# A change to a kernel

A Trainium2 kernel in raw Bass. Each change is traced through the code before it is run; then its result is given, and at the end why.

## The inputs

From the reference program:

~~~python
D_MODEL = 2048
BATCH = 1
SEQ = 256
DEPTH = 1
DEC_BATCH = 8
DEC_SEQ = 4
PAST_LEN = 2048
PAGE_SIZE = 128
D_A = D_MODEL
H_A = 8
DH_A = D_A // H_A
D_B = D_MODEL
G_B = 8
CHUNK = 128
CONV_W = 4
EPS = 1e-6
COLUMN_SPLITS = (("q", D_A), ("k", D_A), ("v", D_A), ("o", D_A), ("za", D_A),
                 ("ig", H_A), ("fg", H_A),
                 ("u", D_B), ("vb", D_B), ("zb", D_B),
                 ("ga", D_MODEL), ("gb", D_MODEL))
kernel_name = "hybrid_mlstm_gmlp_gated_decode_step"
_drawn_inputs = setup_inputs
def setup_inputs(seed: int = 0) -> dict:
    key = jax.random.key(seed)
    ks = jax.random.split(key, 24)
    f32 = jnp.float32
    nrm = lambda k, s, sc: (jax.random.normal(k, s, f32) * sc)
    n_cols = _n_cols()
    return {
        "x_prompt": nrm(ks[0], (BATCH, SEQ, D_MODEL), 1.0),
        "x_sample": nrm(ks[1], (DEC_BATCH, DEC_SEQ, D_MODEL), 1.0),
        "state_mlstm_C": nrm(ks[2], (DEC_BATCH, H_A, DH_A, DH_A), DH_A ** -0.5),
        "state_mlstm_n": nrm(ks[3], (DEC_BATCH, H_A, DH_A), DH_A ** -0.5),
        "state_mlstm_m": nrm(ks[4], (DEC_BATCH, H_A), 1.0),
        "state_conv_qk": nrm(ks[5], (DEC_BATCH, CONV_W - 1, 2 * D_A), 1.0),
        "g_pre": 1.0 + nrm(ks[6], (D_MODEL,), 0.05),
        "w_in": nrm(ks[7], (D_MODEL, n_cols), D_MODEL ** -0.5),
        "b_ig": nrm(ks[8], (H_A,), 0.1),
        "b_fg": jnp.linspace(3.0, 6.0, H_A, dtype=f32) + nrm(ks[9], (H_A,), 0.1),
        "w_conv": nrm(ks[10], (CONV_W, 2 * D_A), CONV_W ** -0.5),
        "b_conv": nrm(ks[11], (2 * D_A,), 0.02),
        "g_head": 1.0 + nrm(ks[12], (H_A, DH_A), 0.05),
        "ln_g": 1.0 + nrm(ks[13], (D_B,), 0.05),
        "ln_b": nrm(ks[14], (D_B,), 0.02),
        "w_s": nrm(ks[15], (G_B, CHUNK, CHUNK), 0.5 * CHUNK ** -0.5),
        "b_s": 1.0 + nrm(ks[16], (G_B, CHUNK), 0.1),
        "w_pa": nrm(ks[17], (D_A, D_MODEL), D_A ** -0.5),
        "w_pb": nrm(ks[18], (D_B, D_MODEL), D_B ** -0.5),
        "w_out": nrm(ks[19], (D_MODEL, D_MODEL), D_MODEL ** -0.5),
        "g_post": 1.0 + nrm(ks[20], (D_MODEL,), 0.05),
    }
def setup_inputs(seed=0):
    import zlib
    import numpy as np
    out = dict(_drawn_inputs(seed))
    spreads = {}
    factors = {'g_head': 3.454, 'ln_b': 2.792}
    for name, (base, spread) in spreads.items():
        noise = np.random.default_rng([zlib.crc32(name.encode()), seed]).standard_normal(out[name].shape)
        drawn = base * np.exp(spread * noise) if base else spread * noise
        out[name] = __import__('jax').numpy.asarray(drawn.astype(out[name].dtype))
    for name, factor in factors.items():
        out[name] = (out[name] * factor).astype(out[name].dtype)
    return out
~~~

## The kernel

This version passes the check below. Parts that the changes do not touch are left out, as marked.

~~~python
import concourse.bass as bass
from concourse import mybir
F32 = mybir.dt.float32
F32R = mybir.dt.float32r
ALU = mybir.AluOpType
ACT = mybir.ActivationFunctionType
ds = bass.ds
P = 128
D = 2048
KT = D // P
HEADS, DH = 8, 256
GROUPS = 8
TP, NB, TS = 256, 8, 4
S = NB * TS
T = TP + S
PW = 256
# ... lines 17 to 36 left out
V0, G0, MB0, H0, MA0, O0 = 0, 8, 24, 40, 80, 96
V_USE, G_USE, MB_USE, H_USE, MA_USE, O_USE = (0, 0), (4, 4), (12, 12), (20, 20), (44, 36), (52, 44)
PAIRS = 104
class Steps:
    def __init__(self, eng, sem, before=0):
        self.eng, self.sem, self.before, self.n = eng, sem, before, 0
    def __call__(self, ins):
        self.n += 1
        ins.then_inc(self.sem, 1)
        self.eng.wait_ge(self.sem, self.before + self.n)
def build(nc, x_prompt, x_sample, state_C, state_n, state_m, state_conv, g_pre, w_in, b_ig, b_fg,
# ... lines 48 to 51 left out
    class Area:
        def __init__(self, start):
            self.at = start
        def __call__(self, name, shape, dt=F32):
            n = 4
            for s in shape[1:]:
                n *= s
            t = nc.alloc_sbuf_tensor_at(name, shape, dt, offset=self.at)
            self.at += (n + 31) // 32 * 32
            assert self.at <= limit, (name, self.at, limit)
            return t
    fixed = Area(base)
# ... lines 64 to 68 left out
    ident = fixed("ident", [P, P])
# ... lines 70 to 75 left out
    rstd = fixed("rstd", [P, 3])
    stat = fixed("stat", [P, 3])
    xpart = fixed("xpart", [P, 3])
    gq = fixed("gq", [P, 3, 96])
    nb = fixed("nb", [P, T + S], F32R)
# ... lines 81 to 88 stand in the diff
    yh = y_("yh", [P, KT, T], F32R)
    yl = y_("yl", [P, KT, T], F32R)
    phase = y_.at
    a = Area(phase)
# ... lines 93 to 139 left out
    gdx = g("gdx", [P, HEADS, NB])
    gmn = g("gmn", [HEADS, 1 + NB])
# ... lines 142 to 155 stand in the diff
    scb = a("scb", [P, 2, S])
# ... lines 157 to 162 stand in the diff
    vz = a("vz", [P, 2, T])
    og = a("og", [P, 2, T])
    tg = og
# ... lines 166 to 172 stand in the diff
    hst = a("hst", [P, 4, S])
    bcrow = a("bcrow", [P, T + S], F32R)
# ... lines 175 to 177 left out
    f3 = a("f3", [P, 3])
    a = Area(after_part)
    tm = a("tm", [P, 2, T])
    sm = a("sm", [P, 2, T])
# ... lines 182 to 195 left out
    ps = nc.alloc_psum_tensor("ps", [P, 8, 512], F32)
    def sem(name):
        return nc.alloc_semaphore(name)
    raw_landed = [sem(f"raw_landed{c}") for c in range(CHUNKS)]
    hi_ready, lo_ready, chunk_done = sem("hi_ready"), sem("lo_ready"), sem("chunk_done")
    slot_free = [sem("slot0_free"), sem("slot1_free")]
    x_in, par_in, gin, w_sp_in, ln_in = ([sem(f"x_in{t}") for t in range(3)], sem("par_in"), sem("gin"),
                                         sem("w_sp_in"), sem("ln_in"))
    x_norm_a, x_in_rest, x_sum = sem("x_norm_a"), sem("x_in_rest"), sem("x_sum")
    ws_row, wsb_mm, wsb_set, n_step = sem("ws_row"), sem("wsb_mm"), sem("wsb_set"), sem("n_step")
    n_turn, n_rows, tt_set = sem("n_turn"), sem("n_rows"), sem("tt_set")
    gw_zero, g_in, table_in = sem("gw_zero"), sem("g_in"), sem("table_in")
    consts, const_v, par_t, par_set = sem("consts"), sem("const_v"), sem("par_t"), sem("par_set")
    x_sq, x_var, x_rstd, x_norm, x_t, x_hi, x_lo = (sem(n) for n in (
        "x_sq", "x_var", "x_rstd", "x_norm", "x_t", "x_hi", "x_lo"))
    vf_set, tok_t, tok_ev = sem("vf_set"), sem("tok_t"), sem("tok_ev")
    of_set, otok_t, otok_ev = sem("of_set"), sem("otok_t"), sem("otok_ev")
    gw_hi, gw_lo, g_mm, g_dve, g_act_in, g_act = (sem(n) for n in (
        "gw_hi", "gw_lo", "g_mm", "g_dve", "g_act_in", "g_act"))
    g_rows, g_t, g_set, ws_t, ws_set, v_var, v_rstd, m_out = (sem(n) for n in (
        "g_rows", "g_t", "g_set", "ws_t", "ws_set", "v_var", "v_rstd", "m_out"))
    gb_in, pool_step = sem("gb_in"), sem("pool_step")
    vn_step, vn_ready, sp_mm, sp_used, yg_ready, yg_hi, vr_out, yg_lo = (sem(n) for n in (
        "vn_step", "vn_ready", "sp_mm", "sp_used", "yg_ready", "yg_hi", "vr_out", "yg_lo"))
    ma_sum, ma_hi, ma_lo = sem("ma_sum"), sem("ma_hi"), sem("ma_lo")
    h_const = sem("h_const")
    hst_in, c_in = sem("hst_in"), [sem("c_in0"), sem("c_in1")]
    hist_t, hist_set, bc_row, bc_mm, w_arg, w_exp = (sem(n) for n in (
        "hist_t", "hist_set", "bc_row", "bc_mm", "w_arg", "w_exp"))
    q_ev, k_ev, v_ev, conv_step, silu_q, silu_k, qm_set = (sem(n) for n in (
        "q_ev", "k_ev", "v_ev", "conv_step", "silu_q", "silu_k", "qm_set"))
    ct_t, ct_ev, s_mm, p_set, cn_set, cn_t, cst_ev = (sem(n) for n in (
        "ct_t", "ct_ev", "s_mm", "p_set", "cn_set", "cn_t", "cst_ev"))
    kt_t, kt_ev, kvs_t, kvs_ev, vt_t, vt_ev, num_mm, den_step, r_set, sq_set, var_set, rs_set, f_set = (
        sem(n) for n in ("kt_t", "kt_ev", "kvs_t", "kvs_ev", "vt_t", "vt_ev", "num_mm", "den_step", "r_set",
                         "sq_set", "var_set", "rs_set", "f_set"))
    h_set, ht_t, z_set, gate_set, yf_set, ya_hi, cp_mm, cp_ev, nn_ev, vm_set, cs_mm, cs_ev = (
        sem(n) for n in ("h_set", "ht_t", "z_set", "gate_set", "yf_set", "ya_hi", "cp_mm", "cp_ev",
                         "nn_ev", "vm_set", "cs_mm", "cs_ev"))
# ... lines 235 to 240 stand in the diff
    def chunked(w):
        return w.rearrange("(c k p) n -> c p k n", k=CK, p=P)
    w_in_v, w_pa_v, w_pb_v, w_out_v = (chunked(w) for w in (w_in, w_pa, w_pb, w_out))
# ... lines 244 to 246 left out
    Cs_out = C_s.rearrange("b h (p v) k -> p b h (v k)", p=P)
# ... lines 248 to 250 left out
    conv_s_v = conv_s.rearrange("b r (s n) -> (b r) s n", s=2)
    block = nc.Block()
# ... lines 253 to 274 stand in the diff
        with sp.Fori(0, GROUPS) as i:
            load_pair(G0 + 2 * i, w_in_v, COL_U + PW * i)
            load_pair(G0 + 1 + 2 * i, w_in_v, COL_ZB + PW * i)
        with sp.Fori(0, 8) as i:
            load_pair(MB0 + 2 * i, w_in_v, COL_GB + PW * i)
# ... lines 280 to 286 stand in the diff
        for i in range(2):
            load_pair(O0 + i, w_out_v, PW * i)
        sp.wait_ge(chunk_done, 4 * O0)
        sp.dma_start(gpost[:], g_post.partition_broadcast(P)).then_inc(g_post_in, 16)
        with sp.Fori(2, 8) as i:
            load_pair(O0 + i, w_out_v, PW * i)
        sp.dma_start(xres[:, 0:2, :], xp_v).then_inc(x_again, 16)
        sp.dma_start(xres[0:S, 2, :], xs_v).then_inc(x_again, 16)
        y_rows = (y_prompt[0, 0:P, :], y_prompt[0, P:TP, :], y_sample.rearrange("b t d -> (b t) d"))
        for k, (n, t, cols) in enumerate(Y_PARTS):
            sp.wait_ge(y_set, k + 1)
            sp.dma_start(y_rows[t][:, cols], otok[0:n, t, cols]).then_inc(y_out, 16)
        sp.wait_ge(y_out, 16 * len(Y_PARTS))
    @block.tensor
    def _(pe):
        def chunk(pair, c, slot, free, mh_, ml_, pieces=None):
            pe.wait_ge(lo_ready, 4 * pair + (c + 1))
            if c == 0 and free is not None:
                pe.wait_ge(slot_free[slot], free)
# ... lines 306 to 370 left out
        def turn_v(s, pair, reused=True):
# ... lines 372 to 380 left out
        def v_body(i, first=False, second=False):
            for s in range(2):
                for c in range(CHUNKS):
# ... lines 384 to 389 left out
                    if c == 1 and not (first and s == 0):
# ... lines 391 to 394 left out
                        if not (first or second):
                            pe.wait_ge(g_set, 1)
# ... lines 397 to 404 left out
        v_body(0, first=True)
# ... lines 406 to 408 left out
        def g_body(i, first=False):
# ... lines 410 to 429 left out
        g_body(0, first=True)
        with pe.Fori(1, GROUPS) as i:
            g_body(i)
        with pe.Fori(0, 8) as i:
            for c in range(CHUNKS):
                chunk(MB0 + 2 * i, c, 0, MB_USE[0] + i, xh, xl)
            pe.wait_ge(yg_lo, GROUPS)
# ... lines 437 to 462 stand in the diff
            if b >= 3:
                pe.wait_ge(cs_ev, 8 * h + b - 2)
            for vh in range(2):
                last = nc.tensor.matmul(ps[:, NEW_BANK[b % 3], DH * vh:DH * vh + DH],
                                        vm[:, b % 4, vh::2], kst[:], start=True, stop=True)
            last.then_inc(cs_mm, 1)
        with pe.Fori(0, HEADS) as h:
            for c in range(CHUNKS):
                chunk(H0 + 5 * h, c, 0, H_USE[0] + 3 * h, xh, xl)
                if c == 2:
                    pe.wait_ge(bc_row, h + 1)
                    pe.wait_ge(hi_ready, 4 * (H0 + 1) + 1 + 20 * h)
                    nc.tensor.matmul(ps[:, X5, 0:T + S], ones8h[:], bcrow[:], start=True, stop=True
                                     ).then_inc(bc_mm, 1)
            for c in range(CHUNKS):
                chunk(H0 + 1 + 5 * h, c, 1, H_USE[1] + 2 * h, xh, xl)
                if c == 0:
                    pe.wait_ge(ws_row, h + 1)
                    nc.tensor.matmul(ps[:, X4, 0:T], ones8h[:], bcrow[:, 0:T], start=True, stop=True
                                     ).then_inc(wsb_mm, 1)
            pe.wait_ge(wsb_set, h + 1)
            for c in range(CHUNKS):
# ... lines 485 to 491 stand in the diff
                    pe.wait_ge(silu_k, 3 * h + 3)
                    pe.wait_ge(w_arg, h + 1)
# ... lines 494 to 509 left out
                if c == 3:
                    pe.wait_ge(kt_ev, h + 1)
                    pe.wait_ge(kv4_set, 2 * h + 2)
                    for j in range(2):
                        pe.transpose(ps[:, X5, P * j:P * j + P], kv4[:, 0, j, :], ident[:])
                        last = pe.transpose(ps[:, X5, DH + P * j:DH + P * j + P],
# ... lines 516 to 522 stand in the diff
                    inter(h, 7)
                    pe.wait_ge(v_ev, h + 1)
                    pe.wait_ge(st_lo, h + 1)
# ... lines 526 to 530 left out
                    pe.wait_ge(slot_free[1], H_USE[1] + 2 + 2 * h)
                    for b in range(2):
                        new_state(h, b)
# ... lines 534 to 544 stand in the diff
                if c == 2:
                    for b in range(4, 6):
                        new_state(h, b)
                if c == 3:
# ... lines 549 to 556 left out
                    pe.wait_ge(cs_ev, 8 * h + 6)
# ... lines 558 to 562 left out
        with pe.Fori(0, 8) as i:
            for c in range(CHUNKS):
                chunk(MA0 + 2 * i, c, 0, MA_USE[0] + i, xh, xl)
            pe.wait_ge(cs_ev, 8 * HEADS)
# ... lines 567 to 569 left out
        def turn_o(s, pair, reused=True):
            pe.wait_ge(of_set, pair + 1)
            if reused:
                pe.wait_ge(otok_ev, pair - 1)
            turn(4 + 2 * s, vf_o[:, s], 0)
            turn(4 + 2 * s, vf_o[:, s], 1).then_inc(otok_t, 1)
        def o_body(i, first=False, second=False):
# ... lines 577 to 590 left out
        o_body(0, first=True)
# ... lines 592 to 596 left out
    def _(act):
        def split_hi(pair, c, first=False):
# ... lines 599 to 619 left out
        split_hi(0, 0, first=True)
# ... lines 621 to 637 left out
        nc.scalar.activation(wg2[:, :, 0:8], wg[:, :, 0:8], ACT.Copy).then_inc(gw_hi, 1)
        nc.scalar.activation(wg2[:, :, 32:40], wg[:, :, 8:16], ACT.Copy).then_inc(gw_hi, 1)
        def v_body(i, first=False, second=False):
            for s in range(2):
                pair = V0 + s + 2 * i
# ... lines 643 to 654 left out
                nc.scalar.activation(vf[:, s], results(s), ACT.Copy).then_inc(vf_set, 1)
                act.wait_ge(vf_set, 2 * i + s + 1)
                act.sem_inc(slot_free[s], 1)
        v_body(0, first=True)
# ... lines 659 to 661 left out
        def g_body(i, first=False):
# ... lines 663 to 666 left out
            nc.scalar.activation(uf[:], results(0), ACT.Copy).then_inc(slot_free[0], 1)
            for c in range(CHUNKS):
                split_hi(G0 + 2 + 2 * i, c)
            nc.scalar.activation(zs_g[:], results(1), ACT.Silu).then_inc(slot_free[1], 1)
            act.wait_ge(yg_ready, i + 1)
            nc.scalar.activation(yh[:, ds(2 * i, 2), :], yf_g[:], ACT.Copy).then_inc(yg_hi, 1)
        g_body(0, first=True)
        with act.Fori(1, GROUPS) as i:
            g_body(i)
        with act.Fori(0, 8) as i:
# ... lines 677 to 682 stand in the diff
        def to_padded(j, slot, done):
            nc.scalar.activation(xp[:, j:j + 2, HIST:XPS], ps[:, 2 * slot:2 * slot + 2, 0:TP],
                                 ACT.Copy).then_inc(done, 1)
# ... lines 686 to 690 left out
        def silu(j, done):
            nc.scalar.activation(qk[:, j:j + 2, 0:TP], acc[:, :, 0:TP], ACT.Silu).then_inc(done, 1)
            for jj in range(2):
                nc.scalar.activation(
                    qk[:, j + jj, TP:T].rearrange("p (b t) -> p b t", t=TS),
# ... lines 696 to 703 stand in the diff
                if c == 3:
                    act.wait_ge(w_arg, h + 1)
                    nc.scalar.activation(W[:, 0:416], W[:, 0:416], ACT.Exp).then_inc(w_exp, 1)
# ... lines 707 to 709 left out
            act.sem_inc(slot_free[0], 1)
            for c in range(CHUNKS):
                split_hi(H0 + 2 + 5 * h, c)
                if c == 0:
                    act.wait_ge(wsb_mm, h + 1)
                    nc.scalar.activation(wsb, ps[:, 4, 0:T], ACT.Copy).then_inc(wsb_set, 1)
# ... lines 716 to 720 left out
            act.sem_inc(slot_free[1], 1)
# ... lines 722 to 727 left out
            nc.scalar.activation(vz[:], results(0), ACT.Copy).then_inc(v_ev, 1)
            act.wait_ge(v_ev, h + 1)
            act.sem_inc(slot_free[0], 1)
            for c in range(CHUNKS):
# ... lines 732 to 739 left out
                if c == 3:
# ... lines 741 to 745 left out
                    nc.scalar.activation(vtok_h[0:S, 2, 0:DH], ps[0:S, 5, DH:2 * DH],
                                         ACT.Copy).then_inc(kvs_ev, 1)
            act.wait_ge(nn_ev, h + 1)
            nc.scalar.activation(og[:], results(1), ACT.Tanh, scale=0.5).then_inc(slot_free[1], 1)
            for c in range(CHUNKS):
                split_hi(H0 + 5 + 5 * h, c)
                if c == 0:
                    act.wait_ge(vt_t, h + 1)
# ... lines 754 to 760 stand in the diff
                    for t, (n, bank) in enumerate(((P, 6), (P, 7), (S, 4))):
                        nc.scalar.activation(hb[0:n, t, :], ps[0:n, bank, 0:DH], ACT.Square,
# ... lines 763 to 773 left out
            act.sem_inc(slot_free[0], 1)
            act.wait_ge(yf_set, h + 1)
            nc.scalar.activation(yh[:, ds(2 * h, 2), :], yf[:], ACT.Copy).then_inc(ya_hi, 1)
            act.wait_ge(cp_mm, h + 1)
            nc.scalar.activation(cpo[:], ps[:, 5, :].rearrange("p (v k) -> p v k", v=2),
                                 ACT.Copy).then_inc(cp_ev, 1)
            act.wait_ge(cp_ev, h + 1)
        with act.Fori(0, 8) as i:
            for c in range(CHUNKS):
                split_hi(MA0 + 1 + 2 * i, c)
            act.wait_ge(slot_free[1], MA_USE[1] + i)
            act.wait_ge(ya_lo, HEADS)
            nc.scalar.activation(tg[:], results(0), ACT.Tanh, scale=0.5).then_inc(slot_free[0], 1)
            for c in range(CHUNKS):
                split_hi(MA0 + 2 + 2 * i, c)
            act.wait_ge(ma_sum, i + 1)
            nc.scalar.activation(mh[:, ds(2 * i, 2), :], sm[:], ACT.Copy, scale=0.5).then_inc(ma_hi, 1)
        def squares(s, pair):
            act.wait_ge(otok_t, pair + 1)
# ... lines 793 to 796 left out
        def o_body(i, first=False, second=False, last=False):
# ... lines 798 to 811 left out
        o_body(0, first=True)
        with act.Fori(1, 3) as i:
            o_body(i)
        o_body(3, last=True)
        squares(1, 7)
    @block.vector
    def _(dve):
# ... lines 819 to 867 left out
        step = Steps(dve, g_dve)
# ... lines 869 to 920 left out
        def gates_d():
            n_turned = ps[:, 7, 384:512].rearrange("p (k n) -> p k n", k=2)
            dve.wait_ge(g_t, 1)
# ... lines 924 to 934 stand in the diff
            nc.vector.tensor_copy(rep4[0:TS, 0:S].rearrange("p (b t) -> p b t", t=TS),
                                  bc(ident[0:TS, 0:TS], 1, [TS, NB, TS]))
# ... lines 937 to 946 left out
        def from_turned(s, pair, col):
            dve.wait_ge(tok_t, pair + 1)
# ... lines 949 to 953 left out
            nc.vector.tensor_copy(vtok[0:S, 2, ds(col, PW)], ps[0:S, b + 1, 0:PW]).then_inc(tok_ev, 1)
# ... lines 955 to 966 left out
        def layer_norm_stats():
# ... lines 968 to 973 left out
            nc.vector.tensor_scalar(stat[:], mv[:, :, 1:2].squeeze(2), EPS, None, ALU.add).then_inc(v_var, 1)
            nc.vector.tensor_scalar(nmu[:], mv[:, :, 0:1].squeeze(2), -1.0, None, ALU.mult).then_inc(v_var, 1)
        def g_body(i, first=False):
# ... lines 977 to 988 left out
            col = ds(DH * i, DH)
# ... lines 990 to 997 left out
            nc.vector.tensor_tensor(vn[0:S, 2, :], vn[0:S, 2, :], lnb[0:S, col], ALU.add).then_inc(vn_ready, 1)
            for c in range(1 if first else 0, CHUNKS):
                split_lo(G0 + 1 + 2 * i, c)
            for c in range(CHUNKS):
                split_lo(G0 + 2 + 2 * i, c)
                if c == 0:
                    dve.wait_ge(sp_mm, i + 1)
                    dve.wait_ge(slot_free[0], G_USE[0] + i + 1)
# ... lines 1006 to 1008 left out
                    nc.vector.tensor_tensor(tt_g[:, :, TP:T].rearrange("p j (n t) -> p j n t", t=TS),
                                            ps[:, 4:6, TP:T].rearrange("p j (n t) -> p j n t", t=TS),
                                            bsb[:, ds(i, 1), 0:TS].unsqueeze(1).broadcast_to([P, 2, NB, TS]),
                                            ALU.add).then_inc(sp_used, 1)
                    dve.wait_ge(sp_used, i + 1)
                    nc.vector.tensor_tensor(tt_g[:], tt_g[:], uf[:], ALU.mult).then_inc(tt_set, 1)
            dve.wait_ge(slot_free[1], G_USE[1] + i + 1)
# ... lines 1016 to 1018 left out
            nc.vector.tensor_tensor(yl[:, ds(2 * i, 2), :], yf_g[:], yh[:, ds(2 * i, 2), :].bitcast(F32),
                                    ALU.subtract).then_inc(yg_lo, 1)
        g_body(0, first=True)
        with dve.Fori(1, GROUPS) as i:
            g_body(i)
        with dve.Fori(0, 8) as i:
            for j in range(2):
                for c in range(CHUNKS):
# ... lines 1027 to 1041 stand in the diff
        nc.vector.memset(q3[:], 1.0)
        nc.vector.memset(f3[:], 1.0)
        nc.vector.memset(W[:], 0.0)
        nc.vector.memset(ones8h[:].bitcast(F32), 1.0).then_inc(h_const, 1)
        dve.wait_ge(h_const, 1)
        def conv(h, j, blk, taps):
            for tap in taps:
                for jj in range(2):
# ... lines 1050 to 1054 left out
                    else:
                        dve.wait_ge(conv_step, 16 * h + (4 * j + 2 * tap + jj - 1))
                        ins = nc.vector.scalar_tensor_tensor(out, src, w_at, out, ALU.mult, ALU.add)
                    ins.then_inc(conv_step, 1)
        def own(part_):
            return qm[:, :, part_:part_ + NB * (2 * S + TS)].rearrange(
# ... lines 1061 to 1070 stand in the diff
            nc.vector.tensor_scalar(vm[:, b % 4, :], vst[:].bitcast(F32), mask8[:, b:b + 1], None,
                                    ALU.mult).then_inc(vm_set, 1)
        def add_state(h, b):
            dve.wait_ge(cs_mm, 8 * h + b + 1)
            nc.vector.scalar_tensor_tensor(Cin[:, b], Cin[:, b], dec_bc[:, ds(8 * h + b, 1)],
                                           ps[:, NEW_BANK[b % 3], :].rearrange("p (v k) -> p v k", v=2),
                                           ALU.mult, ALU.add).then_inc(cs_ev, 1)
        with dve.Fori(0, HEADS) as h:
            nc.vector.tensor_scalar(bcrow[:], nb[:].bitcast(F32), eye8[:, ds(h, 1)], None, ALU.mult).then_inc(bc_row, 1)
            for c in range(CHUNKS):
# ... lines 1081 to 1091 left out
                if c == 2:
# ... lines 1093 to 1095 left out
                    for t, (lo, n, at, mask) in enumerate(((0, P, 0, 0), (P, P, TP, 0), (TP, S, 384, P))):
                        last = nc.vector.scalar_tensor_tensor(
                            W[:, at:at + n], ps[:, 5, lo:lo + n], gq[:, t, ds(h, 1)], keep_w[:, mask:mask + n],
                            ALU.add, ALU.min)
# ... lines 1100 to 1105 stand in the diff
                    dve.wait_ge(q_ev, 3 * h + 3)
                    dve.wait_ge(hist_set, h + 1)
                    conv(h, 0, 0, (0, 1))
                if c == 1:
                    conv(h, 0, 0, (2, 3))
                if c == 3:
                    dve.wait_ge(silu_q, 3 * h + 3)
                    qs = Steps(dve, q_step, 2 * h)
                    qs(nc.vector.tensor_tensor(scb[:], qk[:, 0:2, TP:T], scb[:], ALU.mult))
                    scaled = scb[:].rearrange("p k (b t) -> p k b t", t=TS)
# ... lines 1116 to 1125 stand in the diff
                    conv(h, 2, 16, (2, 3))
                if c == 2:
                    nc.vector.tensor_copy(cn[:, :, 0:3], xp[:, :, TP:XPS])
# ... lines 1129 to 1136 left out
                if c == 3:
                    dve.wait_ge(silu_k, 3 * h + 3)
                    nc.vector.tensor_copy(kv4[:, 0].rearrange("p j (n s) -> p j n s", s=S),
                                          bc(qk[:, 2:4, TP:T], 2, [P, 2, P // S, S])).then_inc(kv4_set, 1)
# ... lines 1141 to 1151 left out
                    nc.vector.tensor_tensor(of_head, of_head, added, ALU.add).then_inc(nn_ev, 1)
            for c in range(CHUNKS):
                split_lo(H0 + 4 + 5 * h, c)
                if c == 2:
                    dve.wait_ge(v_ev, h + 1)
                    nc.vector.tensor_copy(kv4[:, 1].rearrange("p j (n s) -> p j n s", s=S),
                                          bc(vz[:, :, TP:T], 2, [P, 2, P // S, S])).then_inc(kv4_set, 1)
                ct_split(h, 4 + c)
                if c == 0:
# ... lines 1161 to 1165 left out
                    nc.vector.scalar_tensor_tensor(W[0:S, 384:416], ps[0:S, 5, 384:416], DH ** -0.5,
                                                   W[0:S, 384:416], ALU.mult, ALU.mult).then_inc(p_set, 1)
                if c == 3:
# ... lines 1169 to 1172 left out
                    nc.vector.tensor_tensor(vst[2 * S:P], ps[2 * S:P, 5, DH:2 * DH], vst[2 * S:P].bitcast(F32),
                                            ALU.subtract).then_inc(st_lo, 1)
# ... lines 1175 to 1177 left out
            for c in range(CHUNKS):
                split_lo(H0 + 5 + 5 * h, c)
                if c == 0:
                    add_state(h, 0)
                    of_sequence(h, 4)
                    add_state(h, 1)
# ... lines 1184 to 1191 stand in the diff
                    den(nc.vector.tensor_tensor(q3[:], q3[:], gq[:, :, ds(h + 32, 1)].squeeze(2), ALU.max))
                    nc.vector.reciprocal(r3[:], q3[:]).then_inc(r_set, 1)
# ... lines 1194 to 1196 left out
                    nc.vector.tensor_scalar(stat[:], q3[:], 1.0 / DH, EPS, ALU.mult, ALU.add).then_inc(var_set, 1)
# ... lines 1198 to 1200 left out
                    nc.vector.tensor_tensor(f3[:], r3[:], rstd[:], ALU.mult).then_inc(f_set, 1)
# ... lines 1202 to 1205 left out
            dve.wait_ge(slot_free[1], H_USE[1] + 2 + 2 * h)
            nc.vector.scalar_tensor_tensor(og[:], og[:], 1.0, vz[:], ALU.add, ALU.mult).then_inc(gate_set, 1)
# ... lines 1208 to 1214 left out
            nc.vector.tensor_tensor(yl[:, ds(2 * h, 2), :], yf[:], yh[:, ds(2 * h, 2), :].bitcast(F32),
                                    ALU.subtract).then_inc(ya_lo, 1)
            for b in range(6, NB):
                add_state(h, b)
            dve.wait_ge(cs_ev, 8 * h + 8)
# ... lines 1220 to 1222 left out
        with dve.Fori(0, 8) as i:
# ... lines 1224 to 1226 left out
            dve.wait_ge(slot_free[0], MA_USE[0] + i + 1)
            dve.wait_ge(chunk_done, 4 * MA0 + 8 + 8 * i)
            left()
# ... lines 1230 to 1236 stand in the diff
                                           ALU.subtract).then_inc(ma_lo, 1)
        def from_turned_o(s, pair, col):
            dve.wait_ge(o_sq, pair + 1)
# ... lines 1240 to 1244 left out
        def o_body(i, first=False, last=False):
# ... lines 1246 to 1257 left out
        o_body(0, first=True)
        with dve.Fori(1, 3) as i:
            o_body(i)
        o_body(3, last=True)
        from_turned_o(1, 7, 7 * PW)
        nc.vector.tensor_reduce(stat[:], osq[:], mybir.AxisListType.X, ALU.add).then_inc(o_var, 1)
        dve.wait_ge(o_var, 1)
        nc.vector.tensor_scalar(stat[:], stat[:], 1.0 / D, EPS, ALU.mult, ALU.add).then_inc(o_var, 1)
# ... lines 1266 to 1268 left out
        for n, t, cols in Y_PARTS:
            nc.vector.scalar_tensor_tensor(otok[0:n, t, cols], otok[0:n, t, cols], rstd[0:n, t:t + 1],
                                           xres[0:n, t, cols], ALU.mult, ALU.add).then_inc(y_set, 1)
    @block.gpsimd
    def _(pool):
        step = Steps(pool, pool_step)
# ... lines 1275 to 1311 left out
        pool.wait_ge(x_t, KT)
# ... lines 1313 to 1340 left out
        def load_c(h, half_):
            pool.dma_start(Cin[:, 4 * half_:4 * half_ + 4].rearrange("p b v k -> p b (v k)"),
                           Cs_in[:, 4 * half_:4 * half_ + 4, ds(h, 1)].rearrange("p b o n -> p (b o) n")).then_inc(c_in[half_], 16)
        def blocks_of(rows, h, s, g):
            return rows[:, s, ds(DH * h, DH)].rearrange("r (a f) -> r a f", a=2)[:, :, g:g + S]
        def load_hist(h):
            for g in range(0, P, S):
# ... lines 1348 to 1353 stand in the diff
        load_c(0, 0)
# ... lines 1355 to 1360 stand in the diff
            for g in range(0, P, S):
                for s in range(2):
                    pool.dma_start(blocks_of(conv_p_v, h, s, g), cst[g:g + 3, 2 * s:2 * s + 2, :]).then_inc(cst_out, 16)
                    pool.dma_start(blocks_of(conv_s_v, h, s, g), cst[g + 3:g + 27, 2 * s:2 * s + 2, :]
                                   ).then_inc(cst_out, 16)
            if more:
# ... lines 1367 to 1391 stand in the diff
        pool.wait_ge(o_var, 2)
        nc.gpsimd.tensor_tensor(rstd[:], stat[:], half[:], ALU.pow).then_inc(o_rstd, 1)
        for s, n in ((m_out, 2), (vr_out, 16), (cst_out, 128), (nn_out, 2), (cp_out, 8), (cs_out[0], 8),
                     (cs_out[1], 8)):
# ... lines 1396 to 1417 left out
~~~

## The check

Each version is built for the chip and then run in the instruction-level simulator with its race detector on. The run must end, and the outputs must be finite and agree with the reference within bounds. A version can fail by a data race, a semaphore race, a deadlock, NaN or inf, wrong values, a read of memory that it has not written, or a refusal by the build. The simulator fills memory that was never written with NaN and refuses most reads of bytes that still belong to an earlier tile.

## Change 1, to the kernel above

~~~diff
--- before.py
+++ after.py
@@ -81,8 +81,7 @@
     wsr = fixed("wsr", [P, T], F32R)
     dec_bc = fixed("dec_bc", [P, HEADS * NB])
     nacc = fixed("nacc", [P, 2, NB + 1, HEADS])
-    nTh = fixed("nTh", [P, 2, NB * HEADS], F32R)
-    nTl = fixed("nTl", [P, 2, NB * HEADS], F32R)
+    nT = fixed("nT", [P, 2, NB * HEADS, 2], F32R)
     half = fixed("half", [P, 3])
     yarea = fixed.at
     y_ = Area(yarea)
@@ -142,14 +141,17 @@
     ones8 = g("ones8", [P, P])
     assert g.at <= phase
     a = Area(phase)
-    part = a("part", [P, KT, T])
+    part = a("part", [P, 2, T])
+    part_d = nc.dram_tensor("part_d", (8, P, 2 * T), F32)
+    a = Area(phase)
+    Xb = a("Xb", [P, 8, 4, 64])
     after_part = a.at
     a = Area(after_part)
     Cin = a("Cin", [P, NB, 2, DH])
+    Yb = a("Yb", [P, 2, 4, NB, 64])
     CTh = a("CTh", [P, 2, DH + 2], F32R)
-    CTl = a("CTl", [P, 2, DH + 2], F32R)
     ktok = a("ktok", [P, 3, DH])
-    vtok_h = a("vtok_h", [P, 3, DH + 1])
+    vtok_h = a("vtok_h", [P, 3, DH + 2])
     kst = a("kst", [P, DH], F32R)
     vst = a("vst", [P, DH], F32R)
     W = a("W", [P, 512])
@@ -157,6 +159,7 @@
     qk = a("qk", [P, 4, T])
     vm = nc.alloc_sbuf_tensor_at("vm", [P, 4, XPW], F32R, offset=a.at)[:, :, 4:4 + DH]
     xp = a("xp", [P, 4, XPW])
+    cpo = nc.alloc_sbuf_tensor_at("cpo", [P, 2, DH], F32, offset=a.at)
     kv4 = a("kv4", [P, 2, 2, P])
     hb = a("hb", [P, 3, DH])
     acc = hb[:].rearrange("p t d -> p (t d)")[:, 0:2 * XPW].rearrange("p (j c) -> p j c", j=2)
@@ -166,7 +169,6 @@
     wsb = og[:, 0, :]
     yf = og
     qm = a("qm", [P, 2, S + NB * (2 * S + TS)], F32R)
-    cpo = a("cpo", [P, 2, DH])
     cn = a("cn", [P, 4, S])
     cst = a("cst", [P, 4, S])
     hT = a("hT", [P, 4, S])
@@ -235,6 +237,8 @@
     q_step, ct_lo, lo_rows = sem("q_step"), sem("ct_lo"), sem("lo_rows")
     inter_mm = sem("inter_mm")
     ya_lo, st_lo, kv4_set = sem("ya_lo"), sem("st_lo"), sem("kv4_set")
+    xb_set, y_in = sem("xb_set"), [sem("y_in0"), sem("y_in1")]
+    part_free, part_out, part_in = sem("part_free"), sem("part_out"), sem("part_in")
     cst_out, cp_out, nn_out, cs_out = sem("cst_out"), sem("cp_out"), sem("nn_out"), [sem("cs_out0"), sem("cs_out1")]
     x_again, g_post_in, o_sq, osq_set, o_var, o_rstd, y_set, y_out = (sem(n) for n in (
         "x_again", "g_post_in", "o_sq", "osq_set", "o_var", "o_rstd", "y_set", "y_out"))
@@ -253,22 +257,32 @@
     block.__enter__()
     def x_bank(k):
         return 2 + k % 6
-    def turned(b):
-        return ps[:, 6 + b % 2, :].rearrange("p (k v q) -> p k v q", k=2, v=2)
-    def key_major(t):
-        return t[:, :, 0:DH].rearrange("p k (q v) -> p k v q", v=2)
+    def of_c(b):
+        return Yb[:, :, :, b, :]
+    def by_group(t):
+        return t[:, :, 0:DH].rearrange("p k (g r) -> p k g r", g=4)
     @block.sync
     def _(sp):
         sp.dma_start(xt[:, 0, :], xp_v[:, 0, :]).then_inc(x_in[0], 16)
         sp.dma_start(xt[0:S, 2, :], xs_v).then_inc(x_in[2], 16)
         sp.dma_start(xt[:, 1, HALVES[0]], xp_v[:, 1, HALVES[0]]).then_inc(x_in[1], 16)
         sp.dma_start(xt[:, 1, HALVES[1]], xp_v[:, 1, HALVES[1]]).then_inc(x_in_rest, 16)
-        def load_pair(pair, w, col, first=False):
+        def move_blocks(h, half_, g):
+            if g == 0:
+                sp.wait_ge(xb_set, 8 * h + 4 * half_ + 4)
+                sp.nop(nofuse=True)
+            rows = slice(32 * g, 32 * g + 32)
+            for to in range(4):
+                sp.dma_start(Yb[32 * to:32 * to + 32, :, g, 4 * half_:4 * half_ + 4, :],
+                             Xb[rows].rearrange("p (k g) b r -> p k g b r", g=4)[:, :, to]).then_inc(y_in[half_], 16)
+        def load_pair(pair, w, col, first=False, after=None):
             for c in range(CHUNKS):
                 if not first:
                     sp.wait_ge(lo_ready, 4 * pair - 3 + c)
                     sp.nop(nofuse=True)
                 sp.dma_start(raw[:, c], w[c, :, :, ds(col, PW)]).then_inc(raw_landed[c], 16)
+                if after is not None:
+                    move_blocks(*after, c)
         load_pair(V0, w_in_v, COL_VB, first=True)
         with sp.Fori(1, 8) as i:
             load_pair(V0 + i, w_in_v, COL_VB + PW * i)
@@ -280,7 +294,7 @@
             load_pair(MB0 + 1 + 2 * i, w_pb_v, PW * i)
         with sp.Fori(0, HEADS) as h:
             for j, col in enumerate((COL_Q, COL_K, COL_V, COL_O, COL_ZA)):
-                load_pair(H0 + j + 5 * h, w_in_v, col + PW * h)
+                load_pair(H0 + j + 5 * h, w_in_v, col + PW * h, after=(h, j - 2) if j in (2, 3) else None)
         with sp.Fori(0, 8) as i:
             load_pair(MA0 + 2 * i, w_in_v, COL_GA + PW * i)
             load_pair(MA0 + 1 + 2 * i, w_pa_v, PW * i)
@@ -437,26 +451,16 @@
             for c in range(CHUNKS):
                 chunk(MB0 + 1 + 2 * i, c, 1, MB_USE[1] + i, yh, yl)
         X4, X5, X6, X7 = 4, 5, 6, 7
-        def c_turn(h, b):
-            if b % 4 == 0:
-                pe.wait_ge(c_in[b // 4], 16 * h + 16)
-            if b >= 2:
-                pe.wait_ge(ct_lo, 8 * h + b - 1)
-            for kh in range(2):
-                for vh in range(2):
-                    last = pe.transpose(ps[:, X6 + b % 2, DH * kh + P * vh:DH * kh + P * vh + P],
-                                        Cin[:, b, vh, P * kh:P * kh + P], ident[:])
-            last.then_inc(ct_t, 1)
         def inter(h, b):
             pe.wait_ge(ct_lo, 8 * h + b + 1)
             if b == 0:
                 pe.wait_ge(qm_set, h + 1)
             for kh in range(2):
-                for part_ in (CTh, CTl):
-                    last = nc.tensor.matmul(ps[:, X4, 0:DH + 2], qm[:, kh, 2 * S * b:2 * S * b + P],
-                                            part_[:, kh, :], start=(b == 0 and kh == 0 and part_ is CTh),
-                                            stop=(b == NB - 1 and kh == 1 and part_ is CTl),
-                                            skip_group_check=True)
+                nc.tensor.matmul(ps[:, X4, 0:DH + 2], qm[:, kh, 2 * S * b:2 * S * b + P], CTh[:, kh, :],
+                                 start=(b == 0 and kh == 0), stop=False, skip_group_check=True)
+                last = nc.tensor.matmul(ps[:, X4, 0:DH], qm[:, kh, 2 * S * b:2 * S * b + P],
+                                        of_c(b)[:, kh].bitcast(F32R), start=False,
+                                        stop=(b == NB - 1 and kh == 1), skip_group_check=True)
             last.then_inc(inter_mm, 1)
         def new_state(h, b):
             pe.wait_ge(vm_set, 8 * h + b + 1)
@@ -485,7 +489,6 @@
                 chunk(H0 + 2 + 5 * h, c, 0, H_USE[0] + 1 + 3 * h, xh, xl)
                 if c >= 1:
                     inter(h, c - 1)
-                c_turn(h, c)
             for c in range(CHUNKS):
                 chunk(H0 + 3 + 5 * h, c, 1, H_USE[1] + 1 + 2 * h, xh, xl)
                 if c == 0:
@@ -516,7 +519,6 @@
                                             kv4[:, 1, j, :], ident[:])
                     last.then_inc(kvs_t, 1)
                 inter(h, 3 + c)
-                c_turn(h, 4 + c)
             for c in range(CHUNKS):
                 chunk(H0 + 4 + 5 * h, c, 0, H_USE[0] + 2 + 3 * h, xh, xl)
                 if c == 0:
@@ -534,11 +536,11 @@
                 if c == 1:
                     pe.wait_ge(lo_rows, h + 1)
                     pe.wait_ge(vt_ev, h + 1)
-                    nc.tensor.matmul(ps[:, X6, 0:DH + 1], W[:, 0:P], vtok_h[:, 0, :], start=True, stop=True)
-                    nc.tensor.matmul(ps[:, X7, 0:DH + 1], W[:, P:TP], vtok_h[:, 0, :], start=True, stop=False)
-                    nc.tensor.matmul(ps[:, X7, 0:DH + 1], W[:, TP:TP + P], vtok_h[:, 1, :], start=False,
+                    nc.tensor.matmul(ps[:, X6, 0:DH + 1], W[:, 0:P], vtok_h[:, 0, 0:DH + 1], start=True, stop=True)
+                    nc.tensor.matmul(ps[:, X7, 0:DH + 1], W[:, P:TP], vtok_h[:, 0, 0:DH + 1], start=True, stop=False)
+                    nc.tensor.matmul(ps[:, X7, 0:DH + 1], W[:, TP:TP + P], vtok_h[:, 1, 0:DH + 1], start=False,
                                      stop=True)
-                    nc.tensor.matmul(ps[:, X4, 0:DH + 1], W[:, 384:512], vtok_h[:, 2, :],
+                    nc.tensor.matmul(ps[:, X4, 0:DH + 2], W[:, 384:512], vtok_h[:, 2, :],
                                      start=False, stop=True, skip_group_check=True).then_inc(num_mm, 1)
                     for b in range(2, 4):
                         new_state(h, b)
@@ -677,6 +679,7 @@
             for c in range(CHUNKS):
                 split_hi(MB0 + 1 + 2 * i, c)
             act.wait_ge(slot_free[1], MB_USE[1] + i)
+            act.wait_ge(yg_lo, GROUPS)
             nc.scalar.activation(tg[:], results(0), ACT.Tanh, scale=0.5).then_inc(slot_free[0], 1)
             for c in range(CHUNKS):
                 split_hi(MB0 + 2 + 2 * i, c)
@@ -696,8 +699,11 @@
                     acc[:, jj, XPS:XPW].rearrange("p (b t) -> p b t", t=HIST + TS)[:, :, 0:TS],
                     ACT.Silu).then_inc(done, 1)
         def ct_copy(h, b):
-            act.wait_ge(ct_t, 8 * h + b + 1)
-            nc.scalar.activation(key_major(CTh), turned(b), ACT.Copy).then_inc(ct_ev, 1)
+            if b % 4 == 0:
+                act.wait_ge(y_in[b // 4], 256 * h + 256)
+            if b > 0:
+                act.wait_ge(inter_mm, 8 * h + b)
+            nc.scalar.activation(by_group(CTh), of_c(b), ACT.Copy).then_inc(ct_ev, 1)
         with act.Fori(0, HEADS) as h:
             for c in range(CHUNKS):
                 split_hi(H0 + 1 + 5 * h, c)
@@ -754,7 +760,7 @@
                     nc.scalar.activation(vtok_h[:, 0:2, 0:DH], ps[:, 5, :].rearrange("p (t v) -> p t v", t=2),
                                          ACT.Copy).then_inc(vt_ev, 1)
                     act.wait_ge(inter_mm, 8 * h + 8)
-                    nc.scalar.activation(vtok_h[S:2 * S, 2, :], ps[S:2 * S, 4, 0:DH + 1],
+                    nc.scalar.activation(vtok_h[S:2 * S, 2, :], ps[S:2 * S, 4, 0:DH + 2],
                                          ACT.Copy).then_inc(lo_rows, 1)
                 if c == 1:
                     act.wait_ge(r_set, h + 1)
@@ -924,11 +930,12 @@
             nc.vector.tensor_copy(gq[:, 0:2, :], ps[:, 5, 256:448].rearrange("p (t q) -> p t q", t=2))
             nc.vector.tensor_copy(dec_bc[:], ps[:, 5, 448:512])
             nc.vector.tensor_copy(gq[:, 2, :], ps[:, 7, 256:352])
-            step(nc.vector.tensor_copy(nTh[:], n_turned))
+            step(nc.vector.tensor_copy(nT[:, :, :, 0], n_turned))
             nc.vector.tensor_tensor(nacc[:, :, 0:NB, :], n_turned.rearrange("p k (b h) -> p k b h", h=HEADS),
                                     bc(dec_bc[:].rearrange("p (h b) -> p b h", b=NB), 1, [P, 2, NB, HEADS]),
                                     ALU.mult)
-            nc.vector.tensor_tensor(nTl[:], n_turned, nTh[:].bitcast(F32), ALU.subtract).then_inc(g_set, 1)
+            nc.vector.tensor_tensor(nT[:, :, :, 1], n_turned, nT[:, :, :, 0].bitcast(F32), ALU.subtract
+                                    ).then_inc(g_set, 1)
         def w_s_masked():
             dve.wait_ge(ws_t, 1)
             dve.wait_ge(consts, 2)
@@ -1027,15 +1034,17 @@
                     split_lo(MB0 + 1 + j + 2 * i, c)
             dve.wait_ge(slot_free[0], MB_USE[0] + i + 1)
             dve.wait_ge(chunk_done, 4 * MB0 + 8 + 8 * i)
-            nc.vector.scalar_tensor_tensor(part[:, ds(2 * i, 2), :], tg[:], 1.0, ps[:, 2:4, 0:T], ALU.add,
+            dve.wait_ge(part_free, i + 1)
+            nc.vector.scalar_tensor_tensor(part[:], tg[:], 1.0, ps[:, 2:4, 0:T], ALU.add,
                                            ALU.mult).then_inc(slot_free[1], 1)
         dve.wait_ge(vr_out, 32 * GROUPS)
         nc.vector.memset(qm[:].bitcast(F32), 0.0)
         nc.vector.memset(CTh[:].bitcast(F32), 0.0)
-        nc.vector.memset(CTl[:].bitcast(F32), 0.0)
         nc.vector.memset(xp[:, :, 0:HIST], 0.0)
         nc.vector.memset(vtok_h[:, 2, 0:DH], 0.0)
         nc.vector.memset(vtok_h[:, :, DH:DH + 1], 1.0)
+        nc.vector.memset(vtok_h[:, :, DH + 1:DH + 2], 0.0)
+        dve.wait_ge(part_free, 9)
         nc.vector.memset(hb[:], 0.0)
         nc.vector.memset(cn[:, :, 27:S], 0.0)
         nc.vector.memset(r3[:], 1.0)
@@ -1061,10 +1070,17 @@
                 "p k (b x) -> p k b x", x=2 * S + TS)[:, :, :, 0:TS]
         def ct_split(h, b):
             dve.wait_ge(ct_ev, 8 * h + b + 1)
-            for t, n in ((CTh, nTh), (CTl, nTl)):
-                nc.vector.tensor_copy(t[:, :, DH:DH + 1], n[:, :, ds(h + 8 * b, 1)].bitcast(F32))
-            nc.vector.tensor_tensor(key_major(CTl), turned(b), key_major(CTh).bitcast(F32),
+            nc.vector.tensor_copy(CTh[:, :, DH:DH + 2], nT[:, :, ds(h + 8 * b, 1), :].squeeze(2).bitcast(F32))
+            nc.vector.tensor_tensor(of_c(b).bitcast(F32R), of_c(b), by_group(CTh).bitcast(F32),
                                     ALU.subtract).then_inc(ct_lo, 1)
+        def turn_blocks(h, b):
+            if b % 4 == 0:
+                dve.wait_ge(c_in[b // 4], 16 * h + 16)
+            if b == 4:
+                dve.wait_ge(y_in[0], 256 * h + 256)
+            for vh in range(2):
+                last = nc.vector.transpose(Xb[:, :, b % 4, vh::2], Cin[:, b, vh, :])
+            last.then_inc(xb_set, 1)
         def of_sequence(h, b):
             if b >= 4:
                 dve.wait_ge(cs_mm, 8 * h + b - 3)
@@ -1100,6 +1116,9 @@
                     last.then_inc(w_arg, 1)
                     nc.vector.tensor_scalar(bcrow[:, 0:T], wsr[:].bitcast(F32), eye8[:, ds(h, 1)], None,
                                             ALU.mult).then_inc(ws_row, 1)
+                if c >= 2:
+                    for b in (2 * c - 4, 2 * c - 3):
+                        turn_blocks(h, b)
             for c in range(CHUNKS):
                 split_lo(H0 + 2 + 5 * h, c)
                 if c == 0:
@@ -1116,10 +1135,14 @@
                     qs(nc.vector.tensor_copy(own(0), scaled))
                     last = nc.vector.tensor_tensor(own(S), scaled, own(0).bitcast(F32), ALU.subtract)
                     last.then_inc(qm_set, 1)
+                    for b in (4, 5):
+                        turn_blocks(h, b)
             for c in range(CHUNKS):
                 split_lo(H0 + 3 + 5 * h, c)
                 ct_split(h, c)
                 if c == 0:
+                    for b in (6, 7):
+                        turn_blocks(h, b)
                     dve.wait_ge(k_ev, 3 * h + 3)
                     conv(h, 2, 16, (0, 1))
                 if c == 1:
@@ -1184,8 +1207,9 @@
                     of_sequence(h, 5)
                 if c == 1:
                     dve.wait_ge(num_mm, h + 1)
-                    for t, (n, bank) in enumerate(((P, 6), (P, 7), (S, 4))):
-                        last = nc.vector.tensor_copy(f3[0:n, t:t + 1], ps[0:n, bank, DH:DH + 1])
+                    for t in range(2):
+                        nc.vector.tensor_copy(f3[:, t:t + 1], ps[:, 6 + t, DH:DH + 1])
+                    last = nc.vector.tensor_reduce(f3[0:S, 2:3], ps[0:S, 4, DH:DH + 2], mybir.AxisListType.X, ALU.add)
                     den = Steps(dve, den_step, 3 * h)
                     den(last)
                     den(nc.vector.scalar_tensor_tensor(q3[:], f3[:], -1.0, f3[:], ALU.mult, ALU.max))
@@ -1230,7 +1254,8 @@
             nc.vector.scalar_tensor_tensor(tm[:], tg[:], 1.0, ps[:, 2:4, 0:T], ALU.add,
                                            ALU.mult).then_inc(slot_free[1], 1)
             dve.wait_ge(slot_free[1], MA_USE[1] + i + 1)
-            nc.vector.tensor_tensor(sm[:], tm[:], part[:, ds(2 * i, 2), :], ALU.add).then_inc(ma_sum, 1)
+            dve.wait_ge(part_in, 16 * i + 16)
+            nc.vector.tensor_tensor(sm[:], tm[:], part[:], ALU.add).then_inc(ma_sum, 1)
             dve.wait_ge(ma_hi, i + 1)
             nc.vector.scalar_tensor_tensor(ml[:, ds(2 * i, 2), :], sm[:], 0.5,
                                            mh[:, ds(2 * i, 2), :].bitcast(F32), ALU.mult,
@@ -1348,6 +1373,7 @@
                 for s in range(2):
                     pool.dma_start(hst[g:g + HIST * NB, 2 * s:2 * s + 2, :], blocks_of(conv_in_v, h, s, g)
                                    ).then_inc(hst_in, 16)
+        pool.sem_inc(part_free, 1)
         pool.wait_ge(yg_lo, GROUPS)
         pool.wait_ge(tt_set, GROUPS)
         pool.wait_ge(vr_out, 32 * GROUPS)
@@ -1355,6 +1381,12 @@
         load_c(0, 1)
         step(nc.gpsimd.memset(hst[:], 0.0))
         load_hist(0)
+        with pool.Fori(0, 8) as i:
+            pool.wait_ge(slot_free[1], MB_USE[1] + 1 + i)
+            pool.nop(nofuse=True)
+            pool.dma_start(part_d[ds(i, 1)].squeeze(0), part[:].rearrange("p j t -> p (j t)")).then_inc(part_out, 16)
+            pool.wait_ge(part_out, 16 * i + 16)
+            pool.sem_inc(part_free, 1)
         def h_body(h, more=True):
             pool.wait_ge(cst_ev, h + 1)
             pool.nop(nofuse=True)
@@ -1367,25 +1399,37 @@
                 load_hist(h + 1)
             pool.wait_ge(var_set, h + 1)
             nc.gpsimd.tensor_tensor(rstd[:], stat[:], half[:], ALU.pow).then_inc(rs_set, 1)
+            def store_c(half_):
+                pool.wait_ge(cs_ev, 8 * h + 4 * half_ + 4)
+                pool.nop(nofuse=True)
+                pool.dma_start(Cs_out[:, 4 * half_:4 * half_ + 4, ds(h, 1)].rearrange("p b o n -> p (b o) n"),
+                               Cin[:, 4 * half_:4 * half_ + 4].rearrange("p b v k -> p b (v k)")).then_inc(cs_out[half_], 16)
+            store_c(0)
+            if more:
+                pool.wait_ge(cs_out[0], 16 * h + 16)
+                pool.nop(nofuse=True)
+                load_c(h + 1, 0)
             pool.wait_ge(cp_ev, h + 1)
             pool.nop(nofuse=True)
             pool.dma_start(Cp_out[:, ds(h, 1)].rearrange("p o n -> p (o n)"),
                            cpo[:].rearrange("p v k -> p (v k)")).then_inc(cp_out, 16)
-            for half_ in range(2):
-                pool.wait_ge(cs_ev, 8 * h + 4 * half_ + 4)
-                pool.nop(nofuse=True)
-                pool.dma_start(Cs_out[:, 4 * half_:4 * half_ + 4, ds(h, 1)].rearrange("p b o n -> p (b o) n"),
-                               Cin[:, 4 * half_:4 * half_ + 4].rearrange("p b v k -> p b (v k)")).then_inc(cs_out[half_], 16)
+            store_c(1)
             if more:
                 pool.wait_ge(cst_out, 256 * h + 256)
                 pool.wait_ge(cp_out, 16 * h + 16)
-                for half_ in range(2):
-                    pool.wait_ge(cs_out[half_], 16 * h + 16)
-                    pool.nop(nofuse=True)
-                    load_c(h + 1, half_)
+                pool.wait_ge(cs_out[1], 16 * h + 16)
+                pool.nop(nofuse=True)
+                load_c(h + 1, 1)
         with pool.Fori(0, HEADS - 1) as h:
             h_body(h)
         h_body(HEADS - 1, more=False)
+        def load_part(i):
+            pool.dma_start(part[:].rearrange("p j t -> p (j t)"), part_d[ds(i, 1)].squeeze(0)).then_inc(part_in, 16)
+        load_part(0)
+        with pool.Fori(1, 8) as i:
+            pool.wait_ge(ma_sum, i)
+            pool.nop(nofuse=True)
+            load_part(i)
         pool.wait_ge(n_rows, 1)
         pool.dma_start(n_s.rearrange("b h k -> (b h) k"), nout[0:NB * HEADS, :]).then_inc(nn_out, 16)
         pool.dma_start(n_p[0], nout[NB * HEADS:(NB + 1) * HEADS, :]).then_inc(nn_out, 16)
~~~

### Trace

1. The hunks, in order.
- `nTh`/`nTl` become `nT[P,2,64,2]`.
- `part` shrinks to `[P,2,T]` and shares `phase` with the new `Xb`. `part_d` is DRAM. `Cin` starts after `Xb`, `Yb` is new, `CTl` goes, `vtok_h` gains a column.
- `cpo` moves to `offset=a.at` after `xp`; its own space goes.
- Six semaphores are added.
- `turned`/`key_major` become `of_c`/`by_group`.
- SP gains `move_blocks` within `load_pair` for j=2,3.
- PE loses `c_turn`; `inter` reads CTh and Yb; the num matmul in bank 4 is DH+2 wide.
- ACT waits `yg_lo` before tg; `ct_copy` waits `y_in` and `inter_mm`; `lo_rows` is wider.
- DVE: nT writes, `part_free` waits, memsets, `ct_split`, `turn_blocks`, a reduce into f3, a `part_in` wait.
- Pool: part stores, reordered Cin stores and loads, `load_part`.

2. nT. The high half goes to `nT[:, :, :, 0]` under `step`, which waits. The low half then reads it and increments `g_set`. `ct_split` copies the pair at h+8b into CTh columns 256 and 257. Both are written before `g_set`; PE waits for it before its later `turn_v` calls, and DVE, the later reader, waits for their `tok_t`.

3. Space. part/Xb goes from 18432 to 8192 (-10240). Yb adds 2·4·8·64·4 = 16384. CTl removes 2064, padded 2080. cpo removes 2048. vtok_h goes from 3084 to 3096, both padded to 3104. Net growth is 2016 bytes. The total against `limit` cannot be formed, since lines 182 to 195 and others are left out.

4. Does cpo clobber the zeros in `xp[:, :, 0:HIST]`, set once before the heads? vm, declared before xp, skips four columns to spare them. But cpo is placed after `xp = a(...)`, so `a.at` is kv4's start. cpo is 2·256·4 = 2048 bytes and kv4 is 2·2·128·4 = 2048. The alias is kv4 exactly; the zeros survive.

5. cpo against kv4 in time. Head h: kv4 is last read by PE transposes before `kvs_t`; ACT writes cpo after `cp_mm` from later PE work. Head h+1: DVE rewrites kv4 at H0+3, c=3, and the store of cpo must be complete. Pool waits `cp_out, 16*h+16` before `load_c(h+1, 1)`, and `turn_blocks(h+1, 4)` waits `c_in[1]` ≥ 16(h+1)+16 earlier on DVE. That chain closes it.

6. Index map. Cin[p,b,vh,k] = C[2p+vh,k]. A DVE transpose works in 32x32 blocks, so Xb[32g+i, kb, b, 2j+vh] = C[64g+2j+vh, 32kb+i]. The move takes rows 32g, kb = 4k+to, to partitions 32to. Yb[32to+i, k, g, b, r] is then C[64g+r, 128k+32to+i]. The removed c_turn put key 128kh+p on partition p, which matches. `by_group` gives v = 64g+r, natural order. Both DMA sides step partitions in dim 0 only, which the Trainium skill's DMA rules require, and both have shape [32,2,4,64] here.

7. Transpose legality. Input `[P,256]`, output `[P,8,32]`, inner step 2, fp32, SBUF to SBUF. The Trainium skill's Vector engine page gives 32x32 blocks to SBUF. On the shape check of the builder and on fp32 it does not say; some doubt stays.

8. y_in counts. Per half and head: 4 g × 4 `to` × 16 = 256. Head 0 waits 256, head 3 waits 1024, head 7 waits 2048. Only full totals are awaited. Head h+1's moves wait for xb_set from DVE, which follows the waits of head h through ct_ev and ct_lo, so increments do not mix.

9. Can SP block the raw stream? At H0+2, c=0: raw[0] is issued, then SP waits xb_set 8h+4. DVE gives it at H0+1, c=2,3, whose raw loads were issued already. At H0+3, c=0: raw[0] goes first, then SP waits 8h+8. DVE needs H0+2 c=1..3 (issued), blocks 4,5, which need y_in[0] (its g=3 moves come right after raw[3] of H0+2), then `split_lo(H0+3,0)` (issued), `ct_split(h,0)`, then 6,7. ct_ev comes from ACT's ct_copy, whose call lines are left out; with the call beside H0+3's first chunk it needs only y_in[0]. No cycle appears.

10. CTh is now one buffer. `ct_copy(b)` waits inter_mm 8h+b. For b=1, inter(h,0) runs at PE H0+2, c=1, after ct_lo 8h+1. For b=4, inter(h,3) is at H0+3, c=0. For b=0 of the next head, ACT already waited inter_mm 8h+8 before `lo_rows`. The Yb overwrite by DVE follows ct_ev, hence ACT's read; PE waits ct_lo.

11. Xb and Yb reuse. Block 4 overwrites Xb slot 0 after y_in[0] = 256h+256. Block 0 of the next head follows ct_ev 8h+5, after ACT's wait on y_in[1]. Yb of head h+1 is moved after xb_set, after DVE saw num_mm, after all inter matmuls.

12. Bank 4. The first inter matmul has start=True over 258 columns; the Yb one covers 256 without start. Column 256 holds q·n high, column 257 q·n low. vtok_h column 257 is zeroed and rows 32 to 63 of plane 2 are refilled by ACT. The reduce adds both columns for rows 0:32, replacing the old sum. Its PSUM input and SBUF output are legal for DVE. No stale column is read.

13. part in MB. Pool gives 1 first, then 2+i after `part_out` 16i+16. DVE i=0 waits 1, i=4 waits 5, i=7 waits 8; the last value is 9, awaited before the heads write Xb. Pool's store i waits slot_free[1] 13+i, which DVE's write of part raises to 12+i+1. Counts agree. Pool's waits before it (yg_lo, tt_set, vr_out) do not need MB.

14. part in MA. `load_part(0)` follows Pool's wait on cs_ev 64, so the Xb moves are over and part_d was written and awaited. Load i waits ma_sum i; DVE waits 16i+16. Only one is in flight.

15. Cin reordering. `load_c(h+1,0)` follows cs_ev 8h+4 and cs_out[0]; all readers of blocks 0..3 in head h are earlier. Pool's rs_set comes before, so DVE is not starved.

16. Shifted overlays. Cin now begins at phase+8192, and og moved; Pool's three waits cover Cin, and the added yg_lo wait covers tg against the last group's DVE use. Whether tg, or the output-stage tensors, meet a buffer read by an outgoing DMA depends on left-out lines 93 to 139 and 182 to 195.

17. Weighing: no printed line yields a fault. The riskiest new access is `of_c(b).bitcast(F32R)` written in place and read by PE, closed by `pe.wait_ge(ct_lo, 8 * h + b + 1)`. Remaining risk lies in unseen overlays (a race) and builder checks on the transpose. The forecast is a pass.

Verdict before the run: it passes the check (chance of passing: 76 in 100).

### Result

The version passed the check. It also gave the right result on a Trainium2 chip.

## Why change 1 passed

A near version failed with a data race:

~~~text
RaceCondition: Single-core race (core 0)
WRITE(og_136) without proper synchronization with prior op READ(yf_g_87) which is DVE instruction #321, but this WRITE is only synchronized with DVE instructions through #320.
Prior Instruction I-5438 : DVE TensorTensor out=[dt.float32r@yl_72_set:R[DVE_tmp_5445][[4608, 128], [1, 576]]] in=[dt.float32@yf_g_87_set:[[576, 128], [1, 576]], dt.float32@yh_71_set:R[DVE_tmp_5443][[4608, 128], [1, 576]]] op=AluOpType.subtract  update:S[yg_lo]++1
[cut]
~~~

From that version to this one (the hunks that bear on the fault; 6 others are left out):

~~~diff
--- before.py
+++ after.py
@@ -679,4 +680,5 @@
                 split_hi(MB0 + 1 + 2 * i, c)
             act.wait_ge(slot_free[1], MB_USE[1] + i)
+            act.wait_ge(yg_lo, GROUPS)
             nc.scalar.activation(tg[:], results(0), ACT.Tanh, scale=0.5).then_inc(slot_free[0], 1)
             for c in range(CHUNKS):
~~~

Shrinking `part` from `[P, KT, T]` and adding `Xb`, `Yb` moves everything placed after them, `og` included, and `tg = og`. The near version's message pairs a write of `og_136` with the DVE subtract that reads `yf_g_87` and does `update:S[yg_lo]++1`; both sides are named. The write is likely ACT's first `tg[:]` Tanh of the MB loop; the message does not print it.

Nothing else ordered the two. ACT waits `yg_ready`, which precedes the subtract. `slot_free[1]` at 12 is met by ACT's own increments: four `act.sem_inc` calls of `v_body` and the Silu increments of the eight groups. The raw, hi and lo chain reaches only the `split_lo` calls of pair MB0, which stand before that subtract in `g_body`. PE waits `yg_lo` only after the MB0 chunks that fill `results(0)`.

`act.wait_ge(yg_lo, GROUPS)` before the Tanh needs all eight subtracts complete, so the overlay is safe. The rule comes from the message, and from the big-picture page: engines run in parallel and only semaphores order them. The older kernel lacked this wait with `part` 18432 bytes long; likely `og` then lay clear of `yf_g`, whose address is not printed. The chip gave the right result for this version; the near version on a chip: not run.

The trace in hindsight. Step 16 decided it: it names the shift of `og` and says the added wait covers tg against the last group's DVE use. It does not walk why no other edge would do, and step 17 ranks the Yb bitcast as riskiest instead. Recounted: 16384 - 10240 - 2080 - 2048 = 2016 bytes; 4 · 4 · 16 = 256 per half and head; `part_free` ends at 9; `cs_ev` ends at 64. Steps 3, 9 and 16 rested on left-out lines: the limit, the `ct_copy` call and the overlays. The result settles these, and step 7's doubt about the fp32 transpose, for build, simulator and this chip run.

To carry over. When a change resizes a buffer at the head of a shared area, check every later buffer against the earlier phase's last reader and last writer on each engine, and against its DMAs, and find a wait or an explicit drain that shows each of them complete before the first write.
